# A change to a kernel

A Trainium2 kernel in Tile. Each change is traced through the code before it is run; then its result is given, and at the end why.

## The inputs

From the reference program:

~~~python
D_MODEL = 1024
BATCH = 1
SEQ = 256
DEPTH = 2
GRID_W = 64
CTX_LEN = 256
HEAD_DIM = 64
ATTN_SCALE = HEAD_DIM ** -0.5
CONV_A_CH = D_MODEL // 2
CONV_A_WIDTH = 31
CONV_B_CH = D_MODEL // 2
CONV_B_WIDTH = 3
CONV_SPLITS = [CONV_A_CH, 2 * CONV_A_CH, 2 * CONV_A_CH + CONV_B_CH, 2 * CONV_A_CH + 2 * CONV_B_CH]
CONV_IN_COLS = 2 * CONV_A_CH + 3 * CONV_B_CH
CONV_OUT_ROWS = CONV_A_CH + CONV_B_CH
GQA_Q_HEADS = (D_MODEL // 2) // HEAD_DIM
GQA_KV_HEADS = GQA_Q_HEADS // 4
NA_HEADS = (D_MODEL // 2) // HEAD_DIM
NA_WIN_ROWS = 8
NA_WIN_COLS = 16
Q_BLOCK = 128
ROPE_THETA = 10000.0
ROPE_AXIS_DIM = HEAD_DIM // 2
Q_COLS_C = GQA_Q_HEADS * HEAD_DIM
KV_COLS_C = GQA_KV_HEADS * HEAD_DIM
COLS_D = NA_HEADS * HEAD_DIM
ATTN_SPLITS = [Q_COLS_C, Q_COLS_C + KV_COLS_C, Q_COLS_C + 2 * KV_COLS_C,
               Q_COLS_C + 2 * KV_COLS_C + COLS_D, Q_COLS_C + 2 * KV_COLS_C + 2 * COLS_D]
ATTN_IN_COLS = Q_COLS_C + 2 * KV_COLS_C + 3 * COLS_D
N_GROUPS = 4
DEPTH_2 = 1
def setup_inputs(seed=0):
    out = dict(first_inputs(seed))
    for name, value in second_inputs(seed + 1).items():
        if name != "x":
            out[name + "_2"] = value
    return out
def setup_inputs(seed=0):
    import zlib
    import numpy as np
    out = dict(_drawn_inputs(seed))
    spreads = {}
    factors = {'ctx': 5.836,
     'ada_b': 4.859,
     'conv_a_dw_b': 8.0,
     'conv_a_ln_g': 8.0,
     'conv_a_ln_b': 8.0,
     'q_norm_g': 8.0,
     'k_norm_g': 8.0,
     'na_rel_bias': 8.0,
     'router_b1': 8.0,
     'router_b2': 8.0,
     'b_mod_2': 5.639,
     'norm1_g_2': 6.861,
     'ssm_a_re_2': 64.0,
     'ssm_a_im_2': 64.0,
     'ssm_log_dt_2': 64.0,
     'ssm_b_re_2': 64.0,
     'ssm_b_im_2': 64.0,
     'ssm_c_re_2': 64.0,
     'ssm_c_im_2': 64.0,
     'b_ssm_glu_2': 47.168,
     'kv_norm_g_2': 8.0,
     'idx_k_norm_g_2': 8.0,
     'norm2_g_2': 3.901}
    for name, (base, spread) in spreads.items():
        noise = np.random.default_rng([zlib.crc32(name.encode()), seed]).standard_normal(out[name].shape)
        drawn = base * np.exp(spread * noise) if base else spread * noise
        out[name] = jnp.asarray(drawn.astype(out[name].dtype))
    for name, factor in factors.items():
        out[name] = (out[name] * factor).astype(out[name].dtype)
    return out
~~~

## The kernel

This version passes the check below. Parts that the changes do not touch are left out, as marked.

~~~python
from collections import deque
from contextlib import ExitStack
import numpy as np
import concourse.bass as bass
import concourse.tile as tile
from concourse import mybir
F32 = mybir.dt.float32
F32R = mybir.dt.float32r
I32 = mybir.dt.int32
U32 = mybir.dt.uint32
AF = mybir.ActivationFunctionType
OP = mybir.AluOpType
# ... lines 13 to 26 left out
PACE = ((2, 3), (2, 3))
def constants():
# ... lines 29 to 52 left out
    attn = {k: parts.pop(k) for k in ("flip8", "cos", "sin", "wneg")}
    late = {k: parts.pop(k) for k in ("causal", "pair")}
# ... lines 55 to 63 left out
class Kernel:
    def __init__(self, ctx, tc, I, out, dbg=None):
# ... lines 66 to 74 left out
        self.queue = deque()
        self.deferred = []
        self.bg = []
# ... lines 78 to 82 left out
    def build_stream(self):
        I = self.I
        st = []
# ... lines 86 to 89 left out
        def mod(w, sec, halves=(0, 1)):
            for s in sec:
                for h in halves:
                    st.append(("mod", pk(w, s * D + h * 512, 512)))
# ... lines 94 to 97 left out
        for s, m in ((1, []), (0, []), (3, [2]), (4, [3]), (2, [4])):
            st.append(("conv", pk(cw, s * 512, 512)))
            mod(ada[0], m)
        st.append(("convo", kp(I["conv_w_out"][0], 0, 512)))
        mod(ada[0], [5], [0])
        st.append(("convo", kp(I["conv_w_out"][0], 512, 512)))
        mod(ada[0], [5], [1])
        mod(ada[1], [0])
        def experts(l):
            for e in range(NE):
                st.append(("gate", I["expert_w_gate"][l][e].rearrange("(p k) n -> p k n", p=P)))
                st.append(("up", I["expert_w_up"][l][e].rearrange("(p k) n -> p k n", p=P)))
                st.append(("down", I["expert_w_down"][l][e].rearrange("(p k) n -> p k n", p=P)))
            for j in range(EXTRA[l]):
                for kind in ("gate", "up", "down"):
                    st.append((kind, (l, j)))
# ... lines 114 to 116 left out
        for c0, n in ((512, 256), (0, 512), (1280, 512), (1792, 512), (768, 512)):
            st.append(("attn", pk(aw, c0, n)))
        mod(ada[1], [4])
        for h in range(2):
            st.append(("attno", kp(I["attn_w_out"][0], h * 512, 512)))
# ... lines 122 to 125 left out
        st.append(("in2", pk(w2, 0, 512)))
        st += [("space", F32)] * 3
        for c0, n in ((1024, 452), (512, 512)):
            st.append(("in2", pk(w2, c0, n)))
        for s, c0 in ((2, 1476), (3, 2500)):
            for h in range(2):
                mod(wm, [s], [h])
                st.append(("in2", pk(w2, c0 + h * 512, 512)))
        mod(wm, [4])
        wg = I["w_ssm_glu_2"][0]
        for c0 in (1024, 1536, 0, 512):
            st.append(("glu", kp(wg, c0, 512)))
        st.append(("space", F32R))
        for h in range(2):
            st.append(("proj", kp(I["w_attn_proj_2"][0], h * 512, 512)))
        for h in range(2):
            st.append(("out2", kp(I["w_out_2"][0], h * 512, 512)))
        mod(wm, [5])
        for j in range(6):
            n = 512 if j < 5 else 256
            st.append(("ffg", pk(I["w_ffn_gate_2"][0], j * 512, n)))
            st.append(("ffu", pk(I["w_ffn_up_2"][0], j * 512, n)))
            wd = I["w_ffn_down_2"][0]
            st.append(("ffd", wd[j * 512:j * 512 + n, :].rearrange("(k p) n -> p k n", p=P)))
        self.st = st
# ... lines 151 to 156 left out
    def st_fill(self):
        while self.st_emit < len(self.st) and self.st_free and self.st_queue:
# ... lines 159 to 177 left out
    def w(self, kind):
# ... lines 179 to 181 left out
        return self.st_loaded.pop(i), i
    def done(self, *nums):
        self.st_free.extend(self.st_slot.pop(i) for i in nums)
        self.st_fill()
    def push(self, pre, pe):
        self.queue.append((pe, pre() if pre else None))
        while len(self.queue) > LEAD:
            self.pop()
    def pop(self):
        pe, got = self.queue.popleft()
        pe(got)
        self.step()
# ... lines 194 to 199 left out
    def after(self, n, f):
        self.deferred.append((n, f))
    def flush(self):
        while self.queue:
            self.pop()
        while self.deferred:
            self.step()
    def tick(self):
        for g in list(self.bg):
            if next(g, self) is self:
                self.bg.remove(g)
    def slowly(self, g, first, n):
        for _ in range(first):
            yield
        for _ in g:
            for _ in range(n):
                yield
    def paced(self, g, n, m):
        i = 0
        for _ in g:
            yield
            i += 1
            if i % n == 0:
                for _ in range(m - n):
                    yield
    def drain_bg(self):
        while self.bg:
            self.tick()
    def split(self, w):
        a, b = w.shape[1], w.shape[2]
        H = self.hl.tile([P, 1024], F32R, tag="H", name="H")[:, 0:a * b].rearrange("p (a b) -> p a b", a=a)
        L = self.hl.tile([P, 1024], F32R, tag="L", name="L")[:, 0:a * b].rearrange("p (a b) -> p a b", a=a)
        self.act(H, w, AF.Copy)
        self.tt(L, w, H.bitcast(F32), OP.subtract)
        return H, L
    def parts(self, hi, lo, x):
        self.act(hi, x, AF.Copy)
        self.tt(lo, x, hi.bitcast(F32), OP.subtract)
    def features(self, w, c0, n, xh, xl, T, post, bank=None, num=None):
        nk = w.shape[1]
        def pe(HL):
            H, L = HL
            for b in range((n + P - 1) // P):
                m = min(P, n - b * P)
                cs = slice(b * P, b * P + m)
                a = (bank or self.acc)()
                for k in range(nk):
                    self.mm(a[0:m, 0:T], H[:, k, cs], xh[:, k, 0:T], k == 0, False)
                    self.mm(a[0:m, 0:T], H[:, k, cs], xl[:, k, 0:T], False, False)
                    self.mm(a[0:m, 0:T], L[:, k, cs], xh[:, k, 0:T], False, k == nk - 1)
                post(c0 // P + b, a)
        self.push(lambda: self.split(w[:, :, c0:c0 + n]), pe)
        if num is not None:
            self.done(num)
    def tokens(self, w, num, xh, xl, tiles, post, accs=None, first=True, last=True):
        nk, n = w.shape[1], w.shape[2]
        st = accs if accs is not None else {}
        def pe(HL, k):
            H, L = HL
            for t in tiles:
                if t not in st or (accs is None and k == 0):
                    st[t] = self.acc()
                ts = slice(t * P, (t + 1) * P)
                for j in range(2):
                    s, e = first and k + j == 0, last and k + j == nk - 1
                    self.mm(st[t][:, 0:n], xh[:, k + j, ts], H[:, j], s, False)
# ... lines 266 to 272 stand in the diff
            self.done(num)
    def c(self, name):
        t, off = (self.csb, COFF) if name in COFF else (self.asb, AOFF)
        o, n = off[name]
        return t[:, o:o + n]
    def acc(self):
        return self.ps.tile([P, 512], F32, tag="a", bufs=4, name="acc")
    def pd(self):
        return self.ps.tile([P, 512], F32, tag="d", bufs=2, name="pd")
    def pt(self):
        return self.ps.tile([P, 512], F32, tag="t", bufs=2, name="pt")
    def mm(self, out, lhsT, rhs, start, stop):
        self.nc.tensor.matmul(out, lhsT, rhs, start=start, stop=stop)
    def tr(self, out, in_):
        n = in_.shape[0]
        self.nc.tensor.transpose(out, in_, self.c("ident")[0:n, 0:n])
    def copy(self, out, in_):
        self.flip ^= 1
        if self.flip:
            self.nc.vector.tensor_copy(out, in_)
        else:
            self.nc.scalar.activation(out, in_, AF.Copy)
    def act(self, out, in_, f, **kw):
        self.nc.scalar.activation(out, in_, f, **kw)
    def tt(self, out, a, b, op):
        self.nc.vector.tensor_tensor(out=out, in0=a, in1=b, op=op)
    def ts(self, out, a, s1, op0, s2=None, op1=None):
        if op1 is None:
            self.nc.vector.tensor_scalar(out=out, in0=a, scalar1=s1, scalar2=None, op0=op0)
        else:
            self.nc.vector.tensor_scalar(out=out, in0=a, scalar1=s1, scalar2=s2, op0=op0, op1=op1)
    def stt(self, out, a, s, b, op0, op1):
        self.nc.vector.scalar_tensor_tensor(out=out, in0=a, scalar=s, in1=b, op0=op0, op1=op1)
    def dump(self, name, ap):
        if name in self.dbg:
            self.nc.sync.dma_start(self.dbg[name], ap)
    def rsqrt(self, pool, v, n, scale, eps_col, tag):
        x = pool.tile([P, n], F32, tag=tag + "x", name="rx")
        r = pool.tile([P, n], F32, tag=tag + "r", name="rr")
        u = pool.tile([P, n], F32, tag=tag + "u", name="ru")
        self.ts(x, v, scale, OP.mult, eps_col, OP.add)
        self.act(u, x, AF.Sqrt)
        self.nc.vector.reciprocal(r, u)
        self.tt(u, r, r, OP.mult)
        self.tt(u, u, x, OP.mult)
        self.ts(u, u, -0.5, OP.mult, 1.5, OP.add)
        self.tt(r, r, u, OP.mult)
        return r
    def setup(self):
        nc, I, cp = self.nc, self.I, self.cp
        cc = cp.tile([P, 8, 3], F32, name="cc")
        craw = cp.tile([P, 3, 8], F32, name="craw")
        for i, n in enumerate(("c", "c_ctx", "c_2")):
            a = I[n] if n == "c_ctx" else I[n][0]
            nc.sync.dma_start(craw[:, i], a.rearrange("(p k) -> p k", p=P))
        self.csb = cp.tile([P, CONST.shape[1]], F32, name="csb")
        nc.scalar.dma_start(self.csb, I["const"])
        self.modb = cp.tile([P, 3, 6, 8], F32, name="modb")
# ... lines 331 to 375 left out
    def modsec(self, m, s, nsplit=0):
# ... lines 377 to 383 left out
        def pe(HL, w, num, h, k):
# ... lines 385 to 394 left out
            if k == 6:
                self.done(num)
                def end(pool=None):
# ... lines 398 to 400 left out
                    col() if pool else self.after(2, col)
                self.held.append(end) if self.held is not None else end()
        for h in range(2):
            box.pop("w", None)
# ... lines 405 to 417 left out
    def fill(self, n):
        for _ in range(n):
            while self.fillers:
# ... lines 421 to 465 left out
        st = pool.tile([P, 2, 6], F32, tag="bn", bufs=2, name="bn")
# ... lines 467 to 494 left out
    def prepare(self, pool, x, T, G, xh, xl):
        v = {}
        for k in range(10):
# ... lines 498 to 502 left out
            if k > 1:
                self.tt(xl[:, k - 2], v.pop(k - 2), xh[:, k - 2].bitcast(F32), OP.subtract)
    def conv(self):
        nc, I, tc = self.nc, self.I, self.tc
        with ExitStack() as es:
# ... lines 508 to 526 left out
            self.flush()
# ... lines 528 to 532 left out
            def section(f):
                w, num = self.w("conv")
                def post(c, a):
                    f(c, a.rearrange("p (s t) -> p s t", s=2))
                return lambda c: self.features(w, c * P, P, xh, xl, 512, post, None, num if c == 3 else None)
# ... lines 538 to 553 left out
                self.tt(b[:, :, 1:1 + S], a, tmp[:, c], OP.mult)
                self.ts(tmp[:, c], b[:, :, 0:S], self.rcol("conv_b_dw_w", c), OP.mult)
                for j in range(1, 3):
                    self.stt(tmp[:, c], b[:, :, j:j + S], self.rcol("conv_b_dw_w", 4 * j + c), tmp[:, c],
                             OP.mult, OP.add)
            def gate(c, a):
                self.act(tmp[:, c], a, AF.Sigmoid)
            def value(c, a):
                self.tt(ypad[:, c, :, 15:15 + S], a, tmp[:, c], OP.mult)
                if c == 0:
                    self.bg.append(dwconv())
            first, second = section(gate), section(value)
            for c in range(4):
                first(c)
                if c == 0:
                    turn()
                    pt = self.pt()
                    for i in range(4):
                        self.tr(pt[:, i * 32:i * 32 + 31], dwr[:, i * P:(i + 1) * P])
                    nc.vector.tensor_copy(dw, pt[:, 0:P].rearrange("p (c j) -> p c j", c=4)[:, :, 0:31])
                second(c)
            mods = (p for s in (2, 3, 4) for p in self.modsec(0, s))
            for f in (lambda c, a: self.act(tmp[:, c], a, AF.Copy), convb, yb):
                part = section(f)
                for c in range(4):
                    part(c)
                    for _ in range(2):
                        self.push(*next(mods))
            self.push(None, lambda _: [self.parts(view(xh, 4 + c), view(xl, 4 + c), tmp[:, c]) for c in range(4)])
            self.flush()
            self.drain_bg()
            es2.close()
            mix = es.enter_context(tc.tile_pool(name="mix", bufs=1))
            g1 = [self.row(mix, self.modc[:, 0, 2, :, i], f"g1{i}") for i in range(2)]
            w, num = self.w("convo")
            self.fillers.append(self.modsec(0, 5))
            accs = {}
            m = self.pd()
            for c in range(4):
                self.mm(m, ones, ya[:, c], c == 0, c == 3)
            sq = tmp.rearrange("p c s t -> p c (s t)")
            for c in range(4):
                self.tt(ya[:, c], ya[:, c], m, OP.subtract)
                self.act(sq[:, c], ya[:, c], AF.Square)
            self.fill(2)
            m2 = self.pd()
            for c in range(4):
                self.mm(m2, ones, sq[:, c], c == 0, c == 3)
            self.fill(2)
            self.tokens(w[:, 4:8], None, xh[:, 4:8], xl[:, 4:8], range(4), None, accs, True, False)
            rs = pool.tile([P, 512], F32, tag="v", bufs=3, name="rs")
            self.ts(rs, m2, 1e-5, OP.add)
            self.act(rs, rs, AF.Sqrt)
            nc.vector.reciprocal(rs, rs)
            for c in range(4):
                self.tt(ya[:, c], ya[:, c], rs, OP.mult)
                self.act(ya[:, c], ya[:, c], AF.Silu, scale=self.rcol("conv_a_ln_g", c),
# ... lines 611 to 625 stand in the diff
    def mixed(self, pool, x, T, l, g1):
        st = pool.tile([P, T, 2, 6], F32, name="bn")
        mv = pool.tile([P, T, 2], F32, name="mv")
        def half(h):
            def post(t, a):
                cs = slice(h * 512, (h + 1) * 512)
                u = pool.tile([P, 512], F32, tag="mo", bufs=2, name="mo")
                self.tt(u, a, g1[t // 2][:, cs], OP.mult)
                if l == 0:
                    self.stt(x[:, t, cs], x[:, t, cs], ALPHA, u, OP.mult, OP.add)
                else:
                    self.tt(x[:, t, cs], x[:, t, cs], u, OP.add)
                self.nc.vector.bn_stats(st[:, t, h], x[:, t, cs])
                if h == 1:
                    self.nc.vector.bn_aggr(mv[:, t], st[:, t])
                    if t == T - 1:
                        self.normed(pool, mv, T, lambda t: x[:, t])
            return post
        return half
    def normed(self, pool, mv, T, src):
        r = self.rsqrt(pool, mv[:, :, 1], T, 1.0, 1e-5, "ln")
        self.stt(mv[:, :, 0], mv[:, :, 0], -1.0, r, OP.mult, OP.mult)
        for t in range(T):
            if t % 2:
                self.act(self.x[:, t], src(t), AF.Identity, scale=r[:, t:t + 1], bias=mv[:, t, 0:1])
            else:
                self.ts(self.x[:, t], src(t), r[:, t:t + 1], OP.mult, mv[:, t, 0:1], OP.add)
    def folded(self, l):
        n = 2 - l
        self.hG = self.fold(self.small, l, 0, l, 4, 3, n, "hG")
    def mixer_out(self, yh, yl, x, T, l, kind):
        with self.tc.tile_pool(name="mix", bufs=1) as pool:
            g1 = [self.row(pool, self.modc[:, l, 2, :, i], f"g1{i}") for i in range(T // 2)]
            self.folded(l)
            post = self.mixed(pool, x, T, l, g1)
            for h in range(2):
                w, num = self.w(kind)
                self.tokens(w, num, yh, yl, range(T), post(h))
            self.flush()
    def moe(self, l, T):
        nc, I, tc = self.nc, self.I, self.tc
        x = self.x
        Y = None if l else self.dr.tile([(NE + EXTRA[l]) * SLOTS, D], F32, tag=f"Y{l}", name="Y")
        rt = {"wk": self.small.tile([P, 2, T], F32, tag=f"wk{l}", name="wk"),
              "ik": self.small.tile([P, 2, T], I32, tag=f"ik{l}", name="ik")}
        es_rw = ExitStack()
        rp = es_rw.enter_context(tc.tile_pool(name="rw", bufs=1, side="right"))
        self.rw = rp.tile([P, 8, 36], F32, name="rw")
        nc.gpsimd.dma_start(self.rw[:, :, 0:4], I["router_w1"][l].rearrange("(p k) n -> p k n", p=P))
        nc.gpsimd.dma_start(self.rw[:, :, 4:36], I["router_w2"][l].rearrange("(p k) n -> p k n", p=P))
        with ExitStack() as es:
            mp = es.enter_context(tc.tile_pool(name="moe", bufs=1))
            hhl = mp.tile([P, T, 2, 8, P], F32R, name="hhl")
            rt.update(posm=mp.tile([P, T, NE], F32, name="posm"), gA=mp.tile([P, T, NE], F32, name="gA"),
                      cnt=mp.tile([P, NE], F32, name="cnt"), rest=mp.tile([P, NE], F32, name="rest"),
                      nb=mp.tile([P, 1], I32, name="nb"), px=mp.tile([P, T, 2], F32, name="px"),
                      gx=mp.tile([P, T, 2], F32, name="gx"),
                      wts=mp.tile([P, 2, T], F32, name="wts"), pr=mp.tile([P, 2, T], F32, name="pr"),
                      fi=mp.tile([P, 2, T], F32, name="fi"))
            self.ext[l] = mp.tile([P, 2], I32, name="rows")
            with tc.tile_pool(name="route", bufs=1) as rp:
# ... lines 687 to 729 left out
    def combine(self, T):
        nc = self.nc
        h = self.x[:, 2:4]
        with self.tc.tile_pool(name="comb", bufs=1) as cp:
# ... lines 734 to 790 left out
    def route(self, rp, l, T, x, hhl, rt):
# ... lines 792 to 813 left out
        def back(t):
            for u in range(2):
# ... lines 816 to 821 left out
                los.append((hhl[:, t, 1, ks], v, hhl[:, t, 0, ks].bitcast(F32)))
        back(0)
        for _ in range(2):
            self.tt(*los.pop(0), OP.subtract)
# ... lines 826 to 900 left out
        self.flush()
# ... lines 902 to 942 left out
    def residual(self, ep, l, T):
# ... lines 944 to 946 left out
        for i in range(2):
            self.ts(ag[:, i], self.lncol[:, i, l], ALPHA, OP.mult)
            ds.append(self.put(ag[:, i]))
# ... lines 950 to 962 left out
    def experts(self, ep, l, T, Y, hhl, rt):
# ... lines 964 to 983 left out
        def dispatch(xs2, OH, k, n, late=True):
# ... lines 985 to 1000 left out
            self.after(2, put) if late else put()
        def new_xs():
            return [ep.tile([P, 2, 8, P], F32R, tag="xs", bufs=3, name="xs") for _ in range(2)]
        st = {}
        def gemm(key, lhs, w, n, cs, nsplit, end):
            def pe(HL, k):
# ... lines 1007 to 1015 left out
                if k == n - 2:
                    self.after(3, lambda: end(a))
            return [((lambda k=k: self.split(w[:, k:k + 2, cs])) if k // 2 >= n // 2 - nsplit else None,
                     lambda HL, k=k: pe(HL, k)) for k in range(0, n, 2)]
        def down(e, wd):
            hs, ls = halves(e)
            box = {}
            def turn(_):
# ... lines 1024 to 1030 left out
                f() if e == NB - 1 else self.after(2, f)
# ... lines 1032 to 1081 left out
        def spread(q):
# ... lines 1083 to 1094 left out
            def pe(u, HL):
# ... lines 1096 to 1107 left out
                self.after(2, add)
# ... lines 1109 to 1117 left out
        self.bg.append(self.slowly(self.blocks(ep, l, T, rt), 30, 1))
        self.bg.append(self.slowly(self.ssm_tables(), 40, 5) if l else self.slowly(self.residual(ep, l, T), 14, 1))
        full = slice(0, 512)
        behind, adds = None, []
        for e in range(NB + 1):
            q, j = divmod(e, 4)
            turn, rest = behind or (None, [])
            if e == NB:
                for p in adds:
                    self.push(*p)
                self.flush()
# ... lines 1129 to 1133 left out
                self.flush()
                if l:
                    for p in spread(nq - 1):
                        self.push(*p)
                    self.flush()
# ... lines 1139 to 1162 left out
            for i, p in enumerate(jobs):
                self.push(*p)
                if adds and i != 1:
                    self.push(*adds.pop(0))
# ... lines 1167 to 1172 left out
            for p in rest:
                self.push(*p)
                if adds:
                    self.push(*adds.pop(0))
# ... lines 1177 to 1182 left out
            if j >= 2 and q + 1 < nq:
# ... lines 1184 to 1188 left out
                for k in range(4 * (j - 2), 4 * (j - 1)):
                    disp.append((None, lambda _, k=k, c=cur, n=n: dispatch(c, st["OH"], k, n)))
            for i, p in enumerate(gemm("u", lambda xs=xs: xs, w, 8, full, self.nsu - (l and j == 1 and e > 1), end_u)):
                if disp:
                    self.push(*disp.pop(0))
                self.push(*p)
                if l and j == 0 and e and i == 3:
                    adds = spread(q - 1)
                    self.push(*adds.pop(0))
            behind = down(e, self.w("down"))
        self.flush()
# ... lines 1200 to 1275 left out
    def attn(self):
        nc, I, tc = self.nc, self.I, self.tc
        x = self.x
        with ExitStack() as es:
# ... lines 1280 to 1282 left out
            qT = pool.tile([P, 4, S], F32, name="qT")
            kT = pool.tile([P, 512], F32, name="kT")
# ... lines 1285 to 1288 left out
            with tc.tile_pool(name="attni", bufs=1) as ip:
                self.attn_in(ip, x, qT, kT, vc, qdT, kdT, vd)
# ... lines 1291 to 1293 left out
            with tc.tile_pool(name="attnr", bufs=1) as hp:
# ... lines 1295 to 1301 left out
            with tc.tile_pool(name="attnh", bufs=1) as hp:
                self.heads(hp, x, qT, kT, vc, qdT, kdT, vd, oh, ol)
            self.fill(8)
            self.flush()
            self.mixer_out(oh, ol, x, 2, 1, "attno")
    def attn_in(self, pool, x, qT, kT, vc, qdT, kdT, vd):
# ... lines 1308 to 1345 left out
        def post_kv(t, a):
            kk = rms_rope(a[:, 0:P].rearrange("p (h d) -> p h d", d=64), 2, kg, t, t < 2)
            self.copy(vc[:, t], a[:, P:2 * P])
            def turn():
                pt = self.pt()
                self.tr(pt[:, 0:P], kk.rearrange("p h d -> p (h d)"))
                self.copy(kT[:, t * P:(t + 1) * P], pt[:, 0:P])
            self.after(3, turn)
        def post_q(t, a):
            qq = rms_rope(a.rearrange("p (h d) -> p h d", d=64), 8, qg, t, True)
            qv = qq.rearrange("p (i a) d -> p i (a d)", a=2)
            def turn():
# ... lines 1358 to 1360 left out
                self.copy(qT[:, :, t * P:(t + 1) * P], pt.rearrange("p (i q) -> p i q", i=4))
            self.after(6, turn)
# ... lines 1363 to 1366 left out
        for T, dst in ((512, kdT), (None, None), (S, qdT)):
# ... lines 1368 to 1371 left out
            def post(c, a, T=T, dst=dst):
                self.copy(dst[:, c], a[:, 0:T])
            for c in range(4):
                self.features(w, c * P, P, xh, xl, T, post, None, num if c == 3 else None)
        self.flush()
    def heads(self, hp, x, qT, kT, vc, qdT, kdT, vd, oh, ol):
# ... lines 1378 to 1391 left out
        def head(h, na):
# ... lines 1393 to 1397 left out
            else:
                ks = slice(64 * (h // 4), 64 * (h // 4) + 64)
                q, k = qT[ks, h % 4], kT[ks]
# ... lines 1401 to 1403 left out
            def scores():
# ... lines 1405 to 1407 left out
                for t in range(2):
# ... lines 1409 to 1413 left out
                    ss.append(s)
                self.ts(m, m, -0.125, OP.mult)
                for t in range(2):
# ... lines 1417 to 1419 left out
                    ps.append(p)
# ... lines 1421 to 1442 left out
            if 1 <= i < n + 1:
                todo[i - 1][1]()
            if 2 <= i:
                todo[i - 2][2]()
    def rms_mod(self, pool, h, uh, ul, gi, s_sc, s_sh):
        hn = pool.tile([P, 2, D], F32, tag="hn", name="hn")
        ss = pool.tile([P, 2], F32, tag="ss2", name="ss2")
        for t in range(2):
            self.nc.scalar.activation(hn[:, t], h[:, t], AF.Square, accum_out=ss[:, t:t + 1])
        r = self.rsqrt(pool, ss, 2, 1.0 / D, 1e-6, "rm")
        for t in range(2):
            self.ts(hn[:, t], h[:, t], r[:, t:t + 1], OP.mult)
        if self.held:
            self.release(pool)
        G = pool.tile([P, 2, 1, 8], F32, tag="rmG", name="rmG")
        self.tt(G[:, 0, 0], self.gcol[:, gi], self.modc[:, 2, s_sc, :, 0], OP.mult)
        self.nc.vector.tensor_copy(G[:, 1, 0], self.modc[:, 2, s_sh, :, 0])
        self.prepare(pool, hn, 2, G, uh, ul)
    def second(self):
        nc, I, tc = self.nc, self.I, self.tc
        h = self.x[:, 2:4]
        with ExitStack() as es:
            pool = es.enter_context(tc.tile_pool(name="sec", bufs=1))
            self.dump("x4", h)
            ath = pool.tile([P, 4, S], F32R, name="ath")
            atl = pool.tile([P, 4, S], F32R, name="atl")
            yh = pool.tile([P, 4, S], F32R, name="yh")
            yl = pool.tile([P, 4, S], F32R, name="yl")
            with ExitStack() as es2:
                q1 = es2.enter_context(tc.tile_pool(name="sec1", bufs=1))
                uh = q1.tile([P, 8, S], F32R, name="uh")
                ul = q1.tile([P, 8, S], F32R, name="ul")
                with tc.tile_pool(name="rm", bufs=1) as rp:
                    self.rms_mod(rp, h, uh, ul, 0, 1, 0)
                mp = es2.enter_context(tc.tile_pool(name="mid", bufs=1))
                ga, gb, nums = self.middle(mp, uh, ul, yh, yl, ath, atl)
                self.es_ssm.close()
                gp = es2.enter_context(tc.tile_pool(name="glu", bufs=1))
                g1 = self.row(gp, self.modc[:, 2, 2, :, 0], "g1")
                def blocks(kind, xh, xl, n, f):
                    for hh in range(2):
                        w, num = self.w(kind)
                        def post(j, a, hh=hh):
                            f(4 * hh + j, a[:, 0:S])
                        for c0 in range(0, 512, n):
                            self.features(w, c0, n, xh, xl, S, post, None, num if c0 + n == 512 else None)
                def post_g(j, a):
                    gg = gp.tile([P, S], F32, tag="gg", bufs=2, name="gg")
                    self.act(gg, a, AF.Sigmoid, bias=self.rcol("b_ssm_glu_2", 8 + j))
                    self.act(ga[:, j], ga[:, j], AF.Sigmoid)
                    self.tt(ga[:, j], ga[:, j], gg, OP.mult)
                def post_v(j, a):
                    self.act(gb[:, j], gb[:, j], AF.Sigmoid)
                    self.stt(ga[:, j], a, self.rcol("b_ssm_glu_2", j), ga[:, j], OP.add, OP.mult)
                def post_p(j, a):
                    self.tt(gb[:, j], a, gb[:, j], OP.mult)
                    self.tt(ga[:, j], ga[:, j], gb[:, j], OP.add)
# ... lines 1500 to 1507 stand in the diff
                blocks("proj", ath, atl, S, post_p)
                for hh in range(2):
                    w, n = self.w("out2")
                    def post(t, a, hh=hh):
                        cs = slice(hh * 512, (hh + 1) * 512)
                        u = gp.tile([P, 512], F32, tag="mo", bufs=2, name="mo")
                        self.tt(u, a, g1[:, cs], OP.mult)
                        self.tt(h[:, t, cs], h[:, t, cs], u, OP.add)
                    self.tokens(w, n, mh, ml, range(2), post)
                self.flush()
                self.done(*nums, n5)
        self.dump("h1", h)
        with ExitStack() as es:
            pool = es.enter_context(tc.tile_pool(name="ffn", bufs=1))
            uh = pool.tile([P, 8, S], F32R, name="uh")
            ul = pool.tile([P, 8, S], F32R, name="ul")
            self.hold(8)
            self.rms_mod(pool, h, uh, ul, 1, 4, 3)
            g2 = self.row(pool, self.modc[:, 2, 5, :, 0], "g2")
            fg = self.load_bcast(pool, I["final_g_2"], "fg")
            accs = {}
            for t in range(2):
                for hh in range(2):
                    accs[t, hh] = self.acc()
            ss = pool.tile([P, 2], F32, name="ssf")
            def finish(t, hh, a):
                cs = slice(hh * 512, (hh + 1) * 512)
                u = pool.tile([P, 512], F32, tag="mo", bufs=2, name="mo")
                self.tt(u, a, g2[:, cs], OP.mult)
                self.tt(h[:, t, cs], h[:, t, cs], u, OP.add)
            for j in range(6):
                n = 4 if j < 5 else 2
                (wg, ng), (wu, nu), (wd, nd) = self.w("ffg"), self.w("ffu"), self.w("ffd")
                hv = pool.tile([P, 4, S], F32, tag="hv", bufs=2, name="hv")
                hh_ = pool.tile([P, 4, S], F32R, tag="hh", bufs=2, name="hh")
                hl_ = pool.tile([P, 4, S], F32R, tag="hl", bufs=2, name="hl")
                def post_g(c, a, hv=hv):
                    self.act(hv[:, c], a[:, 0:S], AF.Silu)
                def post_u(c, a, hv=hv, hh_=hh_, hl_=hl_):
                    self.tt(hv[:, c], a[:, 0:S], hv[:, c], OP.mult)
                    self.parts(hh_[:, c], hl_[:, c], hv[:, c])
                for c in range(n):
                    self.features(wg, c * P, P, uh, ul, S, post_g, self.pd, ng if c == n - 1 else None)
                for c in range(n):
                    self.features(wu, c * P, P, uh, ul, S, post_u, self.pd, nu if c == n - 1 else None)
                for hh in range(2):
                    cs = slice(hh * 512, (hh + 1) * 512)
                    last = j == 5
                    def post(t, a, hh=hh, last=last):
                        if last:
                            finish(t, hh, a)
                    self.tokens(wd[:, :, cs], nd if hh else None, hh_, hl_, range(2), post,
                                {t: accs[t, hh] for t in range(2)}, j == 0, last)
            self.flush()
            for t in range(2):
                sq = pool.tile([P, D], F32, tag="sqf", name="sqf")
                nc.scalar.activation(sq, h[:, t], AF.Square, accum_out=ss[:, t:t + 1])
# ... lines 1565 to 1698 left out
    def ssm(self, mp, space, xsT, yh, yl):
# ... lines 1700 to 1704 left out
        y = mp.tile([P, 4, S], F32, name="y")
        ini = mp.tile([P, 2, 2], F32, name="ini")
        tmp = mp.tile([P, 2, 2], F32, name="tmp")
        def frames(v):
            return v.rearrange("p c (f t) -> p c f t", t=P)
        def inner(half, jj):
            bu = []
            r0 = 32 * jj
            for i in range(2):
# ... lines 1714 to 1718 left out
                bu.append(pa.rearrange("p (c f t) -> p c f t", c=2, t=P))
            return bu
        def outer(half, jj, V):
            rs = slice(32 * jj, 32 * jj + 32)
            py = self.pt()
            for cc in range(2):
                for i in range(2):
                    self.mm(py[rs, cc * S:(cc + 1) * S], CT[:, 2 * half + cc, i, rs], V[:, cc, i], i == 0, i == 1)
# ... lines 1727 to 1731 left out
        for it, (half, jj) in enumerate(order):
            V = Vs[it % 2]
# ... lines 1734 to 1737 left out
            re, im = V[:, :, 0], V[:, :, 1]
# ... lines 1739 to 1746 left out
            for f in range(2):
                fs = slice(f * P, (f + 1) * P)
                for cc in range(2):
                    j = 4 * (2 * half + cc) + jj
                    for i in range(2):
                        nc.vector.tensor_tensor_scan(W[:, cc, i, fs], mag[:, j:j + 1].to_broadcast([P, P]),
                                                     V[:, cc, i, fs], ini[:, cc, i:i + 1] if f else 0.0,
# ... lines 1754 to 1769 left out
            self.tt(V.rearrange("p c i (f t) -> p c (i f) t", t=P), W.rearrange("p c i (f t) -> p c (i f) t", t=P),
# ... lines 1771 to 1775 left out
            late = lambda half=half, jj=jj, V=V: outer(half, jj, V)
# ... lines 1777 to 1782 left out
        self.act(y, y, AF.Gelu_apprx_tanh)
        self.act(yh, y, AF.Copy)
        yield
        self.tt(yl, y, yh.bitcast(F32), OP.subtract)
    def middle(self, mp, uh, ul, yh, yl, ath, atl):
        nc, I = self.nc, self.I
        kvg = self.load_bcast(mp, I["kv_norm_g_2"][0], "kvg", P)
        kig = self.load_bcast(mp, I["idx_k_norm_g_2"][0], "kig", 64)
        xsT = mp.tile([P, 4, S], F32, name="xsT")
        qiT = mp.tile([P, 2, S], F32, name="qiT")
        ckT = mp.tile([P, S], F32, name="ckT")
        ckv = mp.tile([P, 2, P], F32, name="ckv")
        ki2 = mp.tile([P, 2, 2, 64], F32, name="ki2")
        wi = mp.tile([P, 2, 4], F32, name="wi")
        sq = mp.tile([P, P], F32, name="sq")
        ss = mp.tile([P, 2, 2], F32, name="ss")
        w, num = self.w("in2")
        (space1, num1), (space2, num2), (space3, num3) = (self.w("space") for _ in range(3))
        kv = space3[:, 2048:2952].rearrange("p (t n) -> p t n", t=2)
        uk, uv = space3[:, 3072:3584], space3[:, 3584:4096]
        nc.gpsimd.dma_start(uk, I["w_uk_2"][0].rearrange("c h d -> c (h d)"))
        nc.gpsimd.dma_start(uv, I["w_uv_2"][0].rearrange("c h d -> c (h d)"))
        ga, gb = (space3[:, i * 2048:(i + 1) * 2048].rearrange("p (j t) -> p j t", j=8) for i in range(2))
        qT, kT, V = (space2[:, i * 1024:(i + 1) * 1024] for i in range(3))
        qT, kT = (v.rearrange("p (j t) -> p j t", j=4) for v in (qT, kT))
        V = V.rearrange("p (t d) -> p t d", t=2)
        mask, cz = (space2[:, 3072 + i * 3 * P:3072 + (i + 1) * 3 * P] for i in range(2))
        o, n = LOFF["causal"]
        nc.gpsimd.dma_start(cz, I["late"][:, o:o + n])
        kiT = space2[:, 3840:4096]
        scan = []
        def post_xs(c, a):
            self.copy(xsT[:, c], a[:, 0:S])
            if c == 3:
                scan.append(self.paced(self.ssm(mp, space1, xsT, yh, yl), *PACE[0]))
                self.bg += scan
        for c in range(4):
            self.features(w, c * P, P, uh, ul, S, post_xs, None, num if c == 3 else None)
        def post_kv(t, a):
            self.act(kv[:, t], a[:, 0:452], AF.Copy)
            nc.scalar.activation(sq, kv[:, t, 0:P], AF.Square, accum_out=ss[:, 0, t:t + 1])
            nc.scalar.activation(sq[:, 0:64], kv[:, t, 384:448], AF.Square, accum_out=ss[:, 1, t:t + 1])
            if t == 1:
                self.after(2, norms)
        def norms():
            self.ts(ss[:, 0], ss[:, 0], 0.5, OP.mult)
            r = self.rsqrt(mp, ss.rearrange("p a t -> p (a t)"), 4, 1.0 / 64, 1e-6, "ra")
            for t in range(2):
                self.stt(ckv[:, t], kv[:, t, 0:P], r[:, t:t + 1], kvg, OP.mult, OP.mult)
                self.stt(ki2[:, t], kv[:, t, 384:448].unsqueeze(1).to_broadcast([P, 2, 64]), r[:, 2 + t:3 + t],
                         kig.unsqueeze(1).to_broadcast([P, 2, 64]), OP.mult, OP.mult)
            self.ts(wi, kv[:, :, 448:452], 0.5 * 0.125, OP.mult)
            self.after(2, turn)
        def turn():
            pt = self.pt()
            for t in range(2):
                self.tr(pt[:, t * P:(t + 1) * P], ckv[:, t])
# ... lines 1840 to 1845 stand in the diff
        self.tokens(w2, n2, uh, ul, range(2), post_kv)
        w3, n3 = self.w("in2")
# ... lines 1848 to 1855 stand in the diff
        for dst in (ga, gb):
            for hh in range(2):
                for _ in range(4):
                    self.push(*next(mods))
                w4, n4 = self.w("in2")
                def post(j, a, dst=dst, hh=hh):
                    self.act(dst[:, 4 * hh + j], a[:, 0:S], AF.Copy)
# ... lines 1863 to 1870 stand in the diff
        return ga, gb, (num2, num3)
    def dsa(self, mp, cz, uk, uv, qiT, ckT, kiT, wi, qT, kT, V, mask, ath, atl):
        nc = self.nc
        spans = [(slice(0, P), P), (slice(P, 3 * P), S)]
        for i in range(2):
            a = self.acc()
            for j in range(2):
                k = 2 * i + j
                self.mm(a[:, j * S:(j + 1) * S], uk[:, k * P:(k + 1) * P], ckT, True, True)
            self.act(kT[:, 2 * i:2 * i + 2], a.rearrange("p (j t) -> p j t", j=2), AF.Copy)
        yield
        for kt in range(2):
            a = self.acc()
            self.mm(a, ckT[:, kt * P:(kt + 1) * P], uv, True, True)
            self.act(V[:, kt], a, AF.Copy)
        yield
        for t, (cs, nk) in enumerate(spans):
            sc = mp.tile([P, S], F32, tag="sc", bufs=2, name="sc")[:, 0:nk]
            for u in range(2):
                a = self.acc()
                rs = slice(64 * u, 64 * u + 64)
                for g in range(2):
                    self.mm(a[:, g * nk:(g + 1) * nk], qiT[rs, g, t * P:(t + 1) * P], kiT[rs, 0:nk], True, True)
                rl = mp.tile([P, 2, nk], F32, tag="rl", bufs=1, name="rl")
                self.act(rl, a[:, 0:2 * nk].rearrange("p (g k) -> p g k", g=2), AF.Relu)
                yield
                for g in range(2):
                    h = 2 * g + u
                    self.stt(sc, rl[:, g], wi[:, t, h:h + 1], sc if u + g else cz[:, cs], OP.mult, OP.add)
            m8 = mp.tile([P, 8], F32, tag="m8", bufs=2, name="m8")
            for i in range(8):
                nc.vector.max(out=m8, in_=sc)
                nc.vector.match_replace(out=sc, in_to_replace=m8, in_values=sc, imm_value=-3.0e38)
                if i % 4 == 3:
                    yield
            self.ts(mask[:, cs], sc, -2.0e38, OP.is_gt)
            self.stt(mask[:, cs], mask[:, cs], -BIG, cz[:, cs], OP.mult, OP.add)
        def head(h):
            rs = slice(64 * (h % 2), 64 * (h % 2) + 64)
            q, k = qT[rs, h // 2], kT[rs, h // 2]
            box = {}
            def scores():
                a = self.acc()
                for t, (cs, nk) in enumerate(spans):
                    self.mm(a[:, cs], q[:, t * P:(t + 1) * P], k[:, 0:nk], True, True)
                p = box["p"] = mp.tile([P, 3 * P], F32, tag="p", bufs=3, name="p")
                m = mp.tile([P, 2], F32, tag="m", bufs=4, name="m")
                su = mp.tile([P, 2], F32, tag="su", bufs=4, name="su")
                self.tt(p, a[:, 0:3 * P], mask, OP.add)
                for t, (cs, nk) in enumerate(spans):
                    nc.vector.tensor_reduce(out=m[:, t:t + 1], in_=p[:, cs], axis=AX.X, op=OP.max)
                self.ts(m, m, -0.125, OP.mult)
                box["m"], box["su"] = m, su
            def exp():
                p, m, su = box["p"], box["m"], box["su"]
                for t, (cs, nk) in enumerate(spans):
                    nc.scalar.activation(p[:, cs], p[:, cs], AF.Exp, scale=0.125, bias=m[:, t:t + 1],
# ... lines 1928 to 1933 left out
            def turn():
# ... lines 1935 to 1937 left out
                pT = box["pT"] = mp.tile([P, 3 * P], F32, tag="pT", bufs=2, name="pT")
                self.act(pT, pt[:, 0:3 * P], AF.Copy)
            def values():
                pT = box["pT"]
                pv = self.acc()
                self.mm(pv[rs, 0:S], V[:, 0, h * 64:(h + 1) * 64], pT[:, 0:S], True, False)
                self.mm(pv[rs, P:S], V[:, 1, h * 64:(h + 1) * 64], pT[:, S:3 * P], False, True)
                self.parts(ath[rs, h // 2], atl[rs, h // 2], pv[rs, 0:S])
# ... lines 1946 to 1995 left out
~~~

## The check

Each version is built for the chip and then run in the instruction-level simulator with its race detector on. The run must end, and the outputs must be finite and agree with the reference within bounds. A version can fail by a data race, a semaphore race, a deadlock, NaN or inf, wrong values, a read of memory that it has not written, or a refusal by the build. The simulator fills memory that was never written with NaN and refuses most reads of bytes that still belong to an earlier tile. Tile gives a tile its slot at its first write; tiles of one tag take their slots in the order in which the code first writes them, while other ready work may be reordered; a deadlock over slots is found when the kernel is built.

## Change 1, to the kernel above

~~~diff
--- before.py
+++ after.py
@@ -266,7 +266,7 @@
                     self.mm(st[t][:, 0:n], xl[:, k + j, ts], H[:, j], False, False)
                     self.mm(st[t][:, 0:n], xh[:, k + j, ts], L[:, j], False, e)
                 if last and k == nk - 2:
-                    post(t, st[t])
+                    self.after(2, lambda t=t: post(t, st[t]))
         for k in range(0, nk, 2):
             self.push(lambda k=k: self.split(w[:, k:k + 2]), lambda HL, k=k: pe(HL, k))
         if num is not None:
@@ -611,15 +611,13 @@
                          bias=self.rcol("conv_a_ln_b", c))
             for c in range(4):
                 self.parts(xh[:, c], xl[:, c], ya[:, c])
-            while self.queue:
-                self.pop()
+            self.flush()
             self.folded(0)
             post = self.mixed(mix, x, 4, 0, g1)
             self.tokens(w[:, 0:4], num, xh, xl, range(4), post(0), accs, False, True)
             w, num = self.w("convo")
             self.tokens(w, num, xh, xl, range(4), post(1))
-            while self.queue:
-                self.pop()
+            self.flush()
             self.fillers.append(self.modsec(1, 0))
             self.fill(8)
             self.flush()
@@ -1500,8 +1498,7 @@
                     self.parts(mh[:, j], ml[:, j], ga[:, j])
                 blocks("glu", yh, yl, S, post_g)
                 blocks("glu", yh, yl, S, post_v)
-                while self.queue:
-                    self.pop()
+                self.flush()
                 self.drain_bg()
                 space, n5 = self.w("space")
                 mh, ml = (space[:, i * 2048:(i + 1) * 2048].rearrange("p (j t) -> p j t", j=8) for i in range(2))
@@ -1840,6 +1837,13 @@
                 self.tr(pt[:, S + t * P:S + (t + 1) * P], ki2[:, t].rearrange("p u d -> p (u d)"))
             self.act(ckT, pt[:, 0:S], AF.Copy)
             self.act(kiT, pt[:, S:2 * S], AF.Copy)
+            start()
+        ready = []
+        def start():
+            ready.append(1)
+            if len(ready) == 2:
+                self.bg.append(self.paced(self.dsa(mp, cz, uk, uv, qiT, ckT, kiT, wi, qT, kT, V, mask, ath, atl),
+                                          *PACE[1]))
         w2, n2 = self.w("in2")
         for c in range(2):
             self.features(w2, P + c * P, P, uh, ul, S, lambda j, a: self.copy(qiT[:, j - 1], a[:, 0:S]))
@@ -1848,8 +1852,7 @@
         def post_q(c, a):
             self.copy(qT[:, c], a[:, 0:S])
             if c == 3:
-                self.bg.append(self.paced(self.dsa(mp, cz, uk, uv, qiT, ckT, kiT, wi, qT, kT, V, mask, ath, atl),
-                                          *PACE[1]))
+                start()
         for c in range(4):
             self.features(w3, c * P, P, uh, ul, S, post_q, None, n3 if c == 3 else None)
         mods = (p for q in (2, 3) for p in self.modsec(2, q))
@@ -1863,8 +1866,7 @@
                 for c in range(4):
                     self.features(w4, c * P, P, uh, ul, S, post, None, n4 if c == 3 else None)
         self.mods(2, [4])
-        while self.queue:
-            self.pop()
+        self.flush()
         while scan[0] in self.bg:
             self.tick()
         self.done(num1)
~~~

### Trace

1. The hunks, in order.
 - `tokens`: `post(t, st[t])` at `k == nk - 2` becomes `self.after(2, lambda t=t: post(t, st[t]))`. It touches the PSUM tag `a` (bufs=4) and every consumer of token-major products.
 - `conv`: two `while self.queue: self.pop()` loops become `self.flush()`, one before `folded(0)` and one after the second `convo`.
 - `second`: the loop before `drain_bg` becomes `self.flush()`.
 - `middle`, after `turn`: a `start()` call, a list `ready`, and `start`, which appends `dsa` to `bg` on its second call.
 - `middle`, `post_q`: the direct append becomes `start()`.
 - `middle`, end: the loop before the wait on `scan[0]` becomes `self.flush()`.

2. Binding in the deferred lambda. Does `st[t]` still name the right tile two steps later? `t` is bound by default. `st` is `accs` or a fresh `{}` per call, and `st[t]` is set only when `t not in st or (accs is None and k == 0)`. Inside one call that happens once, before the last trip, and a later call with `accs=None` has its own dict. In `conv`, both halves of the first product share `accs`, and no third call does. In the FFN each call builds `{t: accs[t, hh] ...}`. The binding holds. `post` is a parameter, so rebinding the caller's name changes nothing; the printed posts that depend on loop variables freeze them (`hh=hh`, `last=last`, `half(h)`).

3. The order of deferred calls. In `mixed`, `post(1)` at t runs `bn_aggr(mv[:, t], st[:, t])`, which needs `post(0)`'s `bn_stats` for that t. Take the second `convo`, with eight k-blocks: pushes at k = 0, 2, 4, 6. `post(0)` is deferred at the last push of the first product, `post(1)` four pops later, each by the same count. So `post(0)` comes first provided `step` counts once per pop. The body of `step` is left out, but `pop` ends with `self.step()` and `flush` loops `while self.deferred: self.step()`, so each step must advance the counts. Within one product all four t carry the same count and are appended in t order; `normed` at `t == T - 1` reads `mv` of all t. That needs equal counts to run in list order, which rests on the unprinted `step`.

4. PSUM slots in `conv`. The first product fills four `a` tiles, t = 0..3. At the next pop the second product writes four new `a` tiles, and the reads of the old four are now traced only after one or two such pops. Is this a use of a slot still in use, or a deadlock? A slot is given at the first write, and the release of the old tile depends on all its accessors, the deferred reads included. So the new first write waits for `self.tt(u, a, g1...)`. That VectorE work needs the old matmuls, `g1` and the `mo` ring; none of it needs the new `a` tiles. The matmul waits while other ready work proceeds, so no cycle arises.

5. The same question through `H` and `L`. A split ahead of the queue needs an `H` slot held by a matmul that waits for an `a` slot, which waits for the deferred post on VectorE. The split's subtraction is traced after the post. Its operands are not ready while `H` has no slot, and the post does not depend on the split. There is again no closed loop. The PSUM chapter of the Trainium skill demands that two engines keep off one bank × quadrant at once; the slot wait plus tracked dependencies on each tile put the VectorE read between the old and new matmuls.

6. `first=True, last=False` in `conv`: no post. Then `flush` instead of the pop loop drains deferred calls too, while `accs` holds four `a` tiles. Could a drained call want an `a` tile and stick? `modsec`'s `pe` is left out. Such a call would previously have been traced in the two pops that follow, also while `accs` is open, so the new flush adds no wait on a tile.

7. Are all posts traced before their results are read or their pool closes? `mixer_out`: `self.flush()` inside the `mix` pool. `conv`: the second flush, before the `modsec(1, 0)` filler. `attn_in`: ends in `self.flush()`, after which the pool closes; `post_kv`'s nested `after(3, turn)` and `post_q`'s `after(6, turn)` are also drained, since the loop runs until `deferred` is empty. `out2`: `self.flush()` before `self.done(*nums, n5)`. FFN: with j = 5, nk = 2, so `k == 0 == nk - 2` defers `finish`; `self.flush()` stands before `sq` reads `h`. All of these printed users are covered. The `vd` user lies in lines 1363 to 1371, before that same flush in `attn_in`.

8. Nested deferral: can a deferred call append another safely? The earlier code already had `norms`, itself deferred, calling `self.after(2, turn)`, so `step` handles an append from inside it.

9. `middle`: the chain is now post (2), `norms` (2), `turn` (2). `dsa` reads `ckT`, `kiT`, `wi`, `qT`. `turn` writes `ckT` and `kiT` after `norms` wrote `wi`; `post_q` at c = 3 completes `qT`. `qiT` comes from two `features` ahead of `tokens`. `start` appends only when `len(ready) == 2`, and `turn` and the c = 3 branch each call it once. Whichever comes later starts `dsa`, so no operand is read before it is written. `ready` and `start` are defined before the first push that can reach them.

10. The aliasing in `space3`. `gb` is columns 2048:4096; `kv` is 2048:2952, `uk` 3072:3584, `uv` 3584:4096. If a `gb` write is traced before a delayed read, the read gets the wrong bytes. Counting pops after the last token block: w3 gives 1 to 4; `ga` has two rounds of 4 mods and 4 features, 5 to 20; `gb` hh=0 has mods 21 to 24 and features 25 to 28 over `kv`; hh=1 has mods 29 to 32 and features from 33 over `uk` and `uv`. If each delay of 2 costs up to 3 pops, `kv` is written by about 3, read by `norms` by about 6, and `turn` runs by about 9. `dsa` reads `uk` and `uv` in its first two units; with `PACE[1] = (2, 3)` these take the first ticks, by about pop 13, as long as one tick goes with each step (the body of `step` is unprinted; the passing pacing implies it). That is well before 33. `ga` at 0:2048 overlaps none of them.

11. `space2`: `qT`, `kT`, `V` end at 3072, `mask` at 3456, `cz` at 3840, `kiT` at 4096. The shift in time meets no overlap.

12. The remaining flushes: `flush` in `middle` empties `deferred`, so `start` has been called twice by then. The wait on `scan[0]` is unchanged. In `second`, `drain_bg` still finishes `dsa` before `blocks("proj", ath, atl, ...)` reads `ath`. No new space or operand appears.

13. Weighing: no printed line yields a fault. The riskiest new access is `dsa`'s read of `uk` and `uv` against `gb`, closed by the 33-pop distance, and next the delayed PSUM reads over a full `a` ring, closed by the release that depends on all accessors. What remains is the unprinted `step` and hidden users of `tokens`. The forecast is that the version passes.

Verdict before the run: it passes the check (chance of passing: 87 in 100).

### Result

The version passed the check.

## Why change 1 passed

A near version read memory that it had not written, or went out of bounds:

~~~text
RuntimeError: Attempt to read data for sbuf tensor ckT_14427 (id: 2112) accessed memory that's potentially conflicting with
  - hn_14288 (line 1446, 
~~~

From that version to this one:

~~~diff
--- before.py
+++ after.py
@@ -1838,4 +1838,11 @@
             self.act(ckT, pt[:, 0:S], AF.Copy)
             self.act(kiT, pt[:, S:2 * S], AF.Copy)
+            start()
+        ready = []
+        def start():
+            ready.append(1)
+            if len(ready) == 2:
+                self.bg.append(self.paced(self.dsa(mp, cz, uk, uv, qiT, ckT, kiT, wi, qT, kT, V, mask, ath, atl),
+                                          *PACE[1]))
         w2, n2 = self.w("in2")
         for c in range(2):
@@ -1846,6 +1853,5 @@
             self.copy(qT[:, c], a[:, 0:S])
             if c == 3:
-                self.bg.append(self.paced(self.dsa(mp, cz, uk, uv, qiT, ckT, kiT, wi, qT, kT, V, mask, ath, atl),
-                                          *PACE[1]))
+                start()
         for c in range(4):
             self.features(w3, c * P, P, uh, ul, S, post_q, None, n3 if c == 3 else None)
~~~

The change could most easily have broken at the start of `dsa`. Deferring every `post` in `tokens` by two steps lengthens a chain: `post_kv`, then `self.after(2, norms)`, then `self.after(2, turn)`, and only `turn` writes `ckT` and `kiT`. The near version still appended `dsa` to `bg` from `post_q` at `c == 3`. There the generator's first unit, `self.mm(a[:, j * S:(j + 1) * S], uk[:, k * P:(k + 1) * P], ckT, True, True)`, was traced before `turn`'s `self.act(ckT, pt[:, 0:S], AF.Copy)`. With no earlier write of `ckT` in the code's order, the read had nothing to depend on. The message says so: the read of `ckT` met bytes conflicting with `hn`, the tile of `rms_mod` from the `rm` pool closed before `mid` opened.

Here `start()` is called at the end of `turn` and in `post_q` at `c == 3`, and `if len(ready) == 2:` lets `dsa` in only after the later of the two. So `ckT`, `kiT`, `wi` and `qT` are all written, in traced order, before `dsa` reads them. The rule, that Tile orders a read only behind writes already traced, follows from the code and the message together.

On a chip. No chip run of this version is shown, and a pass in the simulator leaves that open.

The trace in hindsight. The forecast was right. Step 9 decided it: it names `ckT`, `kiT`, `wi` and `qT` and closes on `len(ready) == 2`, the lines that separate this version from the failing one. Step 13 ranks `uk` and `uv` against `gb` as the riskiest access; what failed in the near version, which lacks the gate of step 9, was the read of `ckT` before `turn`. Steps 3, 6 and 10 rested on the unprinted `step` or the left-out lines of `modsec`'s `pe`; the pass settles in the simulator that posts run in a usable order and that `dsa` reads `uk` and `uv` in time, while the pop counts themselves stay not run.

To carry over. When a write is deferred by some steps, list every consumer started by another event, such as a background generator appended from a different callback, and check that its start is gated on the deferred write and not on a count of steps.
